# A change to a kernel

A Trainium2 kernel in raw Bass. Each change is traced through the code before it is run; then its result is given, and at the end why.

## The inputs

From the reference program:

~~~python
D_MODEL = 1024
BATCH = 1
SEQ = 512
DEPTH = 1
EPS = 1e-6
N_MOD = 6
CONV_WIDTH = D_MODEL
CONV_KERNEL = 31
MLSTM_HEADS = 4
MLSTM_HEAD_DIM = D_MODEL // MLSTM_HEADS
MLSTM_WIDTH = MLSTM_HEADS * MLSTM_HEAD_DIM
QK_CONV = 4
CHUNK = 64
D_FF = ((8 * D_MODEL + 3 * 256 - 1) // (3 * 256)) * 256
N_GLU = 2 * CONV_WIDTH
N_QK = 2 * MLSTM_WIDTH
N_V = MLSTM_WIDTH
N_O = MLSTM_WIDTH
N_IF = 2 * MLSTM_HEADS
N_MERGE = 2 * D_MODEL
N_IN = N_GLU + N_QK + N_V + N_O + N_IF + N_MERGE
IN_SPLITS = (N_GLU, N_GLU + N_QK, N_GLU + N_QK + N_V, N_GLU + N_QK + N_V + N_O,
             N_GLU + N_QK + N_V + N_O + N_IF)
F_BIAS_OFFSET = N_GLU + N_QK + N_V + N_O + MLSTM_HEADS
PLE_DIM = 256
D_MIX = D_MODEL
RET_HEADS = 4
RET_HEAD_DIM = 128
RET_WIDTH = RET_HEADS * RET_HEAD_DIM
RET_CHUNK = 128
MLA_HEADS = 8
MLA_NOPE_DIM = 64
MLA_ROPE_DIM = 32
MLA_QK_DIM = MLA_NOPE_DIM + MLA_ROPE_DIM
MLA_V_DIM = 64
MLA_WIDTH = MLA_HEADS * MLA_V_DIM
MLA_Q_LORA = 384
MLA_KV_LORA = 256
def setup_inputs(seed=0):
    out = dict(first_inputs(seed))
    for name, value in second_inputs(seed + 1).items():
        if name != "x":
            out[name + "_2"] = value
    return out
def setup_inputs(seed=0):
    import zlib
    import numpy as np
    out = dict(_drawn_inputs(seed))
    spreads = {}
    factors = {'conv_dw_b': 7.233,
     'conv_ln_b': 8.0,
     'b_conv_pw': 8.0,
     'qk_conv_b': 8.0,
     'mlstm_norm_g': 3.301,
     'mla_q_norm_2': 6.58,
     'mla_kv_norm_2': 4.16,
     'ple_norm_2': 3.585,
     'b_ple_gate_2': 8.0,
     'ret_gn_w_2': 8.0}
    for name, (base, spread) in spreads.items():
        noise = np.random.default_rng([zlib.crc32(name.encode()), seed]).standard_normal(out[name].shape)
        drawn = base * np.exp(spread * noise) if base else spread * noise
        out[name] = __import__('jax').numpy.asarray(drawn.astype(out[name].dtype))
    for name, factor in factors.items():
        out[name] = (out[name] * factor).astype(out[name].dtype)
    return out
~~~

## The kernel

This version passes the check below. Parts that the changes do not touch are left out, as marked.

~~~python
from contextlib import ExitStack
import numpy as np
import concourse.bass as bass
from concourse import mybir
ALU = mybir.AluOpType
ACT = mybir.ActivationFunctionType
AX = mybir.AxisListType
F32 = mybir.dt.float32
F32R = mybir.dt.float32r
I32 = mybir.dt.int32
D, S, T = 1024, 512, 4
NF = 2816
# ... lines 13 to 32 left out
class Engine:
    def __init__(self, sem):
        self.sem, self.n, self.items, self.waited = sem, 0, [], {}
    def wait(self, after):
# ... lines 37 to 42 left out
        sem, value = after
        if self.waited.get(sem, 0) < value:
            self.waited[sem] = value
            self.items.append(lambda e: e.wait_ge(sem, value))
    def do(self, issue, after=None, mark=True):
# ... lines 48 to 52 left out
        sem = self.sem
        self.items.append(lambda e: issue(e).then_inc(sem, 1))
        return (sem, self.n)
    def last(self):
        return (self.sem, self.n)
class Queue:
    def __init__(self, engine):
        self.engine, self.total = engine, {}
    def load(self, sem, out, in_, after=None):
        self.engine.wait(after)
        self.total[sem] = self.total.get(sem, 0) + 16
        self.engine.items.append(lambda e: e.dma_start(out, in_).then_inc(sem, 16))
        return (sem, self.total[sem])
class Slots:
    def __init__(self, n):
        self.free = [(i, []) for i in range(n)]
    def take(self):
        return self.free.pop(0)
    def give(self, i, after):
        self.free.append((i, after))
def program(nc, A, out):
    ctx = ExitStack()
    with ctx:
        def sem(name):
            return ctx.enter_context(nc.semaphore(name))
        base = 16512
        def at(name, off, shape, dt=F32):
            return nc.alloc_sbuf_tensor_at(name, shape, dt, offset=base + off)
        P_ = [ctx.enter_context(nc.psum_tensor(f"bank{i}", [128, 512], F32)) for i in range(8)]
        o = 0
        XT = at("XT", o, [128, 8, S]); o += 16384
        HH = at("HH", o, [128, 8, S], F32R)
        FFO = at("FFO", o, [128, 8, S]); o += 16384
        HL = at("HL", o, [128, 8, S], F32R); o += 16384
        NRAW, NSPL = 4, 3
        RAW = [at(f"raw{i}", o + 4096 * i, [128, 1024]) for i in range(NRAW)]; o += 4096 * NRAW
        SPH = [at(f"sph{i}", o + 4096 * i, [128, 1024], F32R) for i in range(NSPL)]; o += 4096 * NSPL
        SPL = [at(f"spl{i}", o + 4096 * i, [128, 1024], F32R) for i in range(NSPL)]; o += 4096 * NSPL
        V_ = at("vecs", o, [128, NVEC]); o += (NVEC * 4 + 31) // 32 * 32
        C_ = at("consts", o, [128, NCONST]); o += (NCONST * 4 + 31) // 32 * 32
# ... lines 93 to 95 left out
        MOD = at("mod", o, [128, 48]); o += 192
        XP = at("xpad", o, [128, 2, 516])
        TRIG = at("trig", o, [128, 4, S]); o += 4128
        HT = at("htok", o, [128, 4, 258]); o += 4128
        MROW = at("mrow", o, [4, S]); o += 2048
        NT = 6
        RROW = at("rrow", o, [128, S]); o += 2048
        TMP = [at(f"tmp{i}", o + 2048 * i, [128, S]) for i in range(NT)]; o += 2048 * NT
        B = o
        MH = at("midh", B, [128, NFT, S], F32R)
        ML = at("midl", B + NFT * 2048, [128, NFT, S], F32R)
        CP = at("convin", B, [128, 8, 542])
        GC = at("gconv", B, [128, 8, S])
        CO = at("convout", B + 17344, [128, 8, S])
        VT = at("vtok", B + 33728, [128, T, 4, 257])
        QK = at("qk", B + 50176, [128, 2, 4, S])
        HM = at("hm", B + 66560, [128, 8, S])
        SC = at("sc", B + 82944, [128, 1280])
        VB = at("vbias", B + 82944, [128, 1024])
        SEL = at("sel", B + 88064, [4, 4, 128])
        ADA = [at(f"ada{i}", B + 33728 + 8192 * i, [128, 8, 256]) for i in range(6)]
        ROWS = [at(f"row{i}", B + 50176 + 2048 * i, [4, S]) for i in range(4)]
# ... lines 118 to 141 stand in the diff
        PTL = at("ptl", B + 8192, [128, 2, S], F32R)
        EE = at("ee", B + 16384, [128, 8, S])
        print('free', 229368 - base - B - 90112)
        assert base + B + 90112 <= 229368, base + B + 90112
        pe, act, dve, pool, sp = (Engine(sem(n)) for n in ("s_pe", "s_act", "s_dve", "s_pool", "s_sp"))
        loads = Queue(sp)
        s_raw = [sem(f"s_raw{i}") for i in range(NRAW)]
        s_ada = [sem(f"s_ada{i}") for i in range(6)]
        s_out = sem("s_out")
        def once(name, out_, in_, after=None):
            return loads.load(sem(name), out_, in_, after)
        def mm(out_, l, r, start, stop, after=None, mark=False):
            return pe.do(lambda e: e.matmul(out_, l, r, start=start, stop=stop), after, mark)
        def tr(out_, in_, ident, after=None, mark=False):
            return pe.do(lambda e: e.transpose(out_, in_, ident), after, mark)
        def ac(out_, in_, f, after=None, bias=0.0, scale=1.0, accum=None):
            if accum is not None:
                return act.do(lambda e: e.activation(out_, in_, f, bias=bias, scale=scale, accum_out=accum), after)
            return act.do(lambda e: e.activation(out_, in_, f, bias=bias, scale=scale), after)
        def tt(out_, a, b, op, after=None, eng=None):
            return (eng or dve).do(lambda e: e.tensor_tensor(out_, a, b, op), after)
        def ts(out_, a, s1, s2, op0, op1=None, after=None, eng=None):
            if op1 is None:
                return (eng or dve).do(lambda e: e.tensor_scalar(out_, a, s1, None, op0), after)
            return (eng or dve).do(lambda e: e.tensor_scalar(out_, a, s1, s2, op0, op1), after)
        def stt(out_, a, s1, b, op0, op1, after=None):
            return dve.do(lambda e: e.scalar_tensor_tensor(out_, a, s1, b, op0, op1), after)
        def cp(out_, a, after=None, eng=None):
            return (eng or dve).do(lambda e: e.tensor_copy(out_, a), after)
        def setv(out_, v, after=None, eng=None):
            return (eng or pool).do(lambda e: e.memset(out_, v), after)
        def recip(out_, a, after=None):
            return dve.do(lambda e: e.reciprocal(out_, a), after)
        def always(tok):
            return lambda k: tok
        def by_tile(toks):
            return lambda k: toks[k]
        done_already = always([None, None])
        def bstat(out_, a, after=None):
            return dve.do(lambda e: e.bn_stats(out_, a), after)
        def baggr(out_, a, after=None):
            return dve.do(lambda e: e.bn_aggr(out_, a), after)
        def rmax(out_, a, after=None):
            return dve.do(lambda e: e.tensor_reduce(out_, a, AX.X, ALU.max), after)
        def scan(out_, a, b, first, op0, op1, after=None):
            return dve.do(lambda e: e.tensor_tensor_scan(out_, a, b, first, op0, op1), after)
        def vec(name, i, p=slice(0, 128)):
            return V_[p, VEC[name] + i:VEC[name] + i + 1]
        def const(name, p=slice(0, 128)):
            return C_[p, CONST[name]:CONST[name] + 1]
        IDENT = C_[:, 0:128]
        MBIG = C_[:, 128:256]
        MNEG = C_[:, 256:384]
        main, misc, tmp = Slots(4), Slots(4), Slots(NT)
        def mbank():
            i, t = misc.take()
            return 4 + i, P_[4 + i], t
        def mgive(i, t):
            misc.give(i - 4, t)
        def fence():
            return [pe.last(), act.last(), dve.last(), pool.last()]
        class Weights:
# ... lines 204 to 209 left out
            def load(self):
                n = self.loaded
                if n >= len(self.plan):
                    return
                name, tile, first, size = self.plan[n]
                src = A[name][tile, :, first:first + size]
                self.raw_tok[n] = loads.load(s_raw[n % NRAW], RAW[n % NRAW][:, 0:size], src, self.raw_after[n % NRAW])
                self.loaded += 1
# ... lines 218 to 220 left out
            def split(self):
                n = self.cut
                size = self.plan[n][3]
                raw, hi, lo = RAW[n % NRAW][:, 0:size], SPH[n % NSPL][:, 0:size], SPL[n % NSPL][:, 0:size]
                a = ac(hi, raw, ACT.Copy, [self.raw_tok[n], self.spl_after[n % NSPL]])
                b = tt(lo, raw, hi.bitcast(F32), ALU.subtract, [a, self.raw_tok[n], self.spl_after[n % NSPL]],
                       eng=lo_engine[0])
# ... lines 228 to 231 left out
            def ready(self, eng=None):
                was = lo_engine[0]
                lo_engine[0] = eng or was
                while self.cut < min(self.finished + NSPL, len(self.plan)):
                    self.split()
                lo_engine[0] = was
            def take(self, name, tile, first, size):
                self.seen.append((name, tile, first, size))
                n = self.used
                self.used += 1
                if not self.plan:
                    return n, SPH[n % NSPL][:, 0:size], SPL[n % NSPL][:, 0:size], None
                self.ready()
                return n, SPH[n % NSPL][:, 0:size], SPL[n % NSPL][:, 0:size], self.spl_tok[n]
            def done(self, n, tok):
# ... lines 247 to 249 left out
        held = {}
        W = Weights(A["plan"])
        side, spare, rate, due = [], [], [0, 0], [0.0]
        def step(n=1):
            for _ in range(n):
                while side:
                    if next(side[0], True):
                        side.pop(0)
                        continue
                    break
        def flush():
            while side:
                step()
# ... lines 263 to 267 left out
        def gemm(src, tile_no, kt, hi, lo, after, evac):
            b, free = main.take()
            k0 = 0
            while k0 < kt:
                kn = min(CHUNK, kt - k0)
                n, wh, wl, wt = W.take(src, tile_no, k0 * 128, kn * 128)
                for k in range(kn):
                    q, kk = slice(k * 128, (k + 1) * 128), k0 + k
                    mm(P_[b][:], wh[:, q], hi(kk), kk == 0, False, [wt, free, after(kk)[0]])
                    mm(P_[b][:], wl[:, q], hi(kk), False, False)
                    if k in (3, 7):
                        between()
                for k in range(kn):
                    q, kk = slice(k * 128, (k + 1) * 128), k0 + k
                    t = mm(P_[b][:], wh[:, q], lo(kk), False, kk == kt - 1, [after(kk)[1]], mark=(k == kn - 1))
                W.done(n, t)
                k0 += kn
                if k0 < kt:
                    between()
            held["bank"] = b
            freed = evac(P_[b], t)
# ... lines 289 to 295 stand in the diff
                n, wh, wl, wt = W.take(src, tile_no, 0, 1024)
                group.append((b, free, n, wh, wl, wt, evac, then))
            last = {}
            for k in range(9):
                if feed:
                    feed(k)
                for b, free, n, wh, wl, wt, _, _ in group:
                    if k < 8:
                        q = slice(k * 128, (k + 1) * 128)
                        mm(P_[b][:], wh[:, q], hi(k), k == 0, False, [wt, free, after(k)[0]])
                        mm(P_[b][:], wl[:, q], hi(k), False, False)
                    if k:
                        q = slice((k - 1) * 128, k * 128)
                        last[n] = mm(P_[b][:], wh[:, q], lo(k - 1), False, k == 8, [after(k - 1)[1]], mark=(k == 8))
                    if k == 8:
                        W.done(n, last[n])
            W.ready(dve)
            if hook:
                hook()
# ... lines 315 to 348 left out
        def scratch(n):
            if small[0] + n > 256:
                small[0] = 0
            a = small[0]
            small[0] += n
            return SM[:, a:a + n]
        kept = [0]
        def keepc(n):
            kept[0] += n
            assert kept[0] <= 176
            return KEEP[:, kept[0] - n:kept[0]]
        def rsqrt_cols(src, n, scale, after):
            v, q, r = scratch(n), scratch(n), scratch(n)
            t = ts(v, src, scale, EPS, ALU.mult, ALU.add, after)
            t = ac(q, v, ACT.Sqrt, t)
            return r, recip(r, q, t)
        class SumSq:
# ... lines 366 to 376 left out
            def columns(self):
                b, bank, free = mbank()
                for t in range(T):
                    tok = mm(bank[:, t:t + 1], TMP[self.a][:, t * 128:(t + 1) * 128], ONES[:, 0:1], True, True,
                             [self.t, free, ones], mark=(t == T - 1))
                tmp.give(self.a, [tok])
                return bank[:, 0:T], tok, b
        def spread(r, after):
            i, free = tmp.take()
            b, bank, bfree = mbank()
            for t in range(T):
                q = slice(t * 128, (t + 1) * 128)
                d = ts(TMP[i][:, q], IDENT, r[:, t:t + 1], None, ALU.mult, after=[after, free, cst])
                tok = mm(bank[:, q], ONES[:], TMP[i][:, q], True, True, [d, bfree], mark=(t == T - 1))
            tmp.give(i, [tok])
            return b, bank, tok
# ... lines 393 to 397 left out
        def cut(x, hi, lo, after, shift=None, scale=None, eng=None):
# ... lines 399 to 412 left out
        def normed(x, n, scale, rows, after, hi, lo, shift=None):
            b, bank, rt = rows
            out_ = [[None, None] for _ in range(n)]
            js = [None] * n
            last = [None]
# ... lines 418 to 447 left out
        def ada_load(n, after=None):
# ... lines 449 to 492 left out
        h_tok = []
# ... lines 494 to 547 left out
        b, bank, rt = rows
# ... lines 549 to 562 left out
        hi, lo = (lambda k: HH[:, k, :]), (lambda k: HL[:, k, :])
# ... lines 564 to 601 left out
        gemms([job for i in range(8) for job in glu(i)], hi, lo, by_tile(h_tok), feed=mod_feed)
# ... lines 603 to 619 left out
            def evac(t, bank, tok):
                dst = VT[:, t, 2 * blk:2 * blk + 2, 0:256]
                c = tt(dst, bank[:].rearrange("p (a b) -> p a b", a=2),
                       VB[:, blk * 512:(blk + 1) * 512].rearrange("p (a b) -> p a b", a=2), ALU.add,
                       [tok, vb_tok, f])
                v_tok.append(c)
                return [c]
            gemm_tok("w_v", blk, 8, hi, lo, done_already, evac)
        IR, LF, BR, CR = ROWS
# ... lines 629 to 705 left out
        def attend(h, qk_done):
# ... lines 707 to 757 left out
            for t in range(T):
                z_ = bstat(st6[:, 6 * t:6 * t + 6], HT[:, t, 0:256], ht[t])
            for t in range(T):
                z_ = baggr(ag[:, 2 * t:2 * t + 2], st6[:, 6 * t:6 * t + 6], z_)
# ... lines 762 to 769 left out
            rr, d5 = rsqrt_cols(w_, 4, 1.0, d4)
            d6 = tt(u_, r_, rr, ALU.mult, [d5, d2])
            for t in range(T):
                d7 = ts(HT[:, t, 0:256], HT[:, t, 0:256], agv[:, t, 0:1], u_[:, t:t + 1], ALU.subtract, ALU.mult,
# ... lines 774 to 777 left out
            for d_ in range(2):
                b_, bk, free = mbank()
                for t in range(T):
                    tk_ = tr(bk[:, t * 128:(t + 1) * 128], HT[:, t, d_ * 128:(d_ + 1) * 128], IDENT, [d7, free],
                             mark=(t == 3))
# ... lines 783 to 796 left out
        z_tok = [None] * 8
        def gate_mul(bname, boff):
            def make(i):
                def evac(bank, t):
                    j, free = tmp.take()
                    a = ac(TMP[j][:], bank[:], ACT.Sigmoid, [t, free], bias=vec(bname, boff + i))
                    c = tt(HM[:, i, :], HM[:, i, :], TMP[j][:], ALU.mult, [a, hm_tok[i]])
                    hm_tok[i] = c
                    tmp.give(j, [c])
                    return [a]
                return evac
            return make
        mk = gate_mul("b_o", 0)
# ... lines 810 to 814 left out
        rate[1] = 2.15
        mk = gate_mul("b_mg", 8)
# ... lines 817 to 821 left out
        j0, free = tmp.take()
# ... lines 823 to 826 left out
            def evac(bank, t_):
                gc_tok[i] = ac(GC[:, i, :], bank[:], ACT.Sigmoid, [t_, f], bias=vec("b_mg", i))
                return [gc_tok[i]]
            return evac
        def layer_norm(t):
# ... lines 832 to 852 left out
            b, bank, rt = spread(r, ct_)
            for z in range(8):
                c = tt(CO[:, z, :], CO[:, z, :], bank[:], ALU.mult, [rt, conv_tok[z]])
                s_ = ac(CO[:, z, :], CO[:, z, :], ACT.Silu, c, bias=vec("ln_b", z), scale=vec("ln_g", z))
# ... lines 857 to 865 left out
        z_tok, jobs = [], []
        for i in range(8):
            def evac(bank, t_, i=i):
                j, free = tmp.take()
                a = stt(TMP[j][:], bank[:], vec("b_pw", i), GC[:, i, :], ALU.add, ALU.mult, [t_, gc_tok[i], free])
                c = tt(TMP[j][:], TMP[j][:], HM[:, i, :], ALU.add, [a, hm_tok[i]])
                z_ = cut(TMP[j][:], HH[:, i, :], HL[:, i, :], [c, f])
                tmp.give(j, z_)
                z_tok.append(z_)
                return [a]
            jobs.append(("w_pw", i, evac, None))
        gemms(jobs, lambda k: AH[:, k, :], lambda k: AL[:, k, :], by_tile(a_tok))
        x_tok = [xt] * 8
        rate[:] = [0, 0]
        lo_engine[0] = dve
        ss = SumSq()
        def out_evac(i):
            def evac(bank, t_):
                x_tok[i] = stt(XT[:, i, :], bank[:], MOD[:, 16 + i:17 + i], XT[:, i, :], ALU.mult, ALU.add,
                               [t_, x_tok[i], modb])
# ... lines 886 to 892 stand in the diff
        ggt = tt(gg, V_[:, VEC["g_fin"]:VEC["g_fin"] + 8], V_[:, VEC["g_pre"]:VEC["g_pre"] + 8], ALU.mult, vecs)
        def ffn_up(tiles, h_tok, f, rows=None, hook=None):
            mid, jobs = [], []
            def part(i):
                pend = {}
                def keep(bank, t):
                    j, free = tmp.take()
                    if rows is None:
                        pend["a"] = ac(TMP[j][:], bank[:], ACT.Silu, [t, free])
                        freed = pend["a"]
                    else:
                        freed = tt(TMP[j][:], bank[:], RROW[:], ALU.mult, [t, free, rows[0]])
                        pend["a"] = ac(TMP[j][:], TMP[j][:], ACT.Silu, freed)
                    pend["j"] = j
                    return [freed]
                def evac(bank, t):
                    j = pend["j"]
                    b = c = tt(TMP[j][:], TMP[j][:], bank[:], ALU.mult, [t, pend["a"]])
                    if rows is not None:
                        c = tt(TMP[j][:], TMP[j][:], RROW[:], ALU.mult, c)
                    z_ = cut(TMP[j][:], MH[:, i, :], ML[:, i, :], [c, f], eng=pool if rows is not None else None)
                    tmp.give(j, z_)
                    mid.append(z_)
                    return [b]
                return [(*tiles(i, 0), keep, None), (*tiles(i, 1), evac, None)]
            for i in range(NFT):
                jobs += part(i)
# ... lines 920 to 925 stand in the diff
        trig = []
        def rotary():
            j, free = tmp.take()
            posi = TMP[j][:].bitcast(I32)
            pt = once("l_pos", posi, A["pos"].broadcast_to([128, S]), free)
            k, free2 = tmp.take()
            yield
            pf = cp(TMP[k][:], posi, [pt, free2])
            kk = TMP[j][:]
            u = pf
            f = fence()
            for z, (inv, sg) in enumerate((("invr", "sgr"), ("invm", "sgm"))):
                ang = TRIG[:, 2 * z, :]
                t = ts(ang, TMP[k][:], const(inv), None, ALU.mult, after=[pf, f, cst])
                for m in (2048.0, 1.0):
                    u = ts(kk, ang, 1.0 / (m * 2 * np.pi), MAGIC, ALU.mult, ALU.add, [t, u])
                    u = ts(kk, kk, MAGIC, None, ALU.subtract, after=u)
                    for cc in (TWO_PI_1, TWO_PI_2, TWO_PI_3):
                        t = stt(ang, kk, -cc * m, ang, ALU.mult, ALU.add, [u, t])
# ... lines 945 to 948 left out
                s_ = ac(sn, ang, ACT.Sin, [t, f])
                s_ = ac(sn, sn, ACT.Copy, s_, scale=const(sg))
# ... lines 951 to 961 left out
        h_tok = []
        def down_evac(i):
            def evac(bank, t_):
# ... lines 965 to 972 left out
                return [x_tok[i]]
            return evac
        side.append(rotary())
        rate[0] = 1
        for i in range(8):
            gemm("w_down1", i, NFT, lambda k: MH[:, k, :], lambda k: ML[:, k, :], by_tile(mid), down_evac(i))
        flush()
        rate[0] = 1
        RCOL = keepc(4)
        rrow = [None]
        def final_rows():
            c1, t1, b1 = ss1.columns()
            c2, t2, b2 = ss2.columns()
            r1, t1 = rsqrt_cols(c1, T, 1.0 / D, t1)
            mgive(b1, [t1])
            v = scratch(4)
            t = tt(v, r1, r1, ALU.mult, t1)
            v2 = scratch(4)
            t = tt(v2, v, c2, ALU.mult, [t, t2])
# ... lines 992 to 1016 stand in the diff
            def evac(bank, t):
                a = tt(dst, bank[:], RROW[:], ALU.mult, [t, f, rrow[0]])
                toks.append(a)
                ss.add(dst, a, eng=pool)
                return [a]
            return evac
        for i in range(3):
            gemm(W2, 12 + i, 8, hi, lo, by_tile(h_tok), scaled(CQ[:, i, :], cq_tok, ssq))
        for i in range(2):
            gemm(W2, 15 + i, 8, hi, lo, by_tile(h_tok), scaled(CKV[:, i, :], ckv_tok, sskv))
        def rope_rows(dst, bank, after):
            j, free = tmp.take()
            k, free2 = tmp.take()
            a = tt(TMP[j][64:96, :], bank[64:96, :], COSM[64:96, :], ALU.mult, [after, trig, free])
            b = tt(TMP[k][64:96, :], bank[96:128, :], SINM[96:128, :], ALU.mult, [after, trig, free2])
            c = tt(dst, TMP[j][64:96, :], TMP[k][64:96, :], ALU.add, [a, b])
            tmp.give(j, [c])
            tmp.give(k, [c])
            return [a, b], c
        def evac_kr(bank, t):
            ab, c = rope_rows(KR[64:96, :], bank, [t, f])
# ... lines 1038 to 1147 stand in the diff
                ab, c = rope_rows(QH[64:96, i, :], bank, [t, f2, a])
# ... lines 1149 to 1156 stand in the diff
                b = cp(KH[0:64, 2 * i + 1, :], bank[64:128, :], [t, f, a])
                kh_tok.extend([a, b])
# ... lines 1159 to 1177 stand in the diff
            q = slice(t * 128, (t + 1) * 128)
            b_, bk, free = mbank()
            m0 = mm(bk[:, 0:wdt], QH[:, h, q], KH[:, h, 0:wdt], True, True, [qh_tok[h], kh_tok, free], mark=True)
            m0 = tt(bk[:, q], bk[:, q], MNEG, ALU.add, m0)
            mx, nmx = scratch(1), scratch(1)
            m1 = rmax(mx, bk[:, 0:wdt], m0)
# ... lines 1184 to 1190 stand in the diff
            h, t = divmod(n, T)
            wdt = (t + 1) * 128
            j = st_[n]["j"]
            b_, bk, free = mbank()
            for k in range(t + 1):
                tk_ = tr(bk[:, k * 128:(k + 1) * 128], TMP[j][:, k * 128:(k + 1) * 128], IDENT,
# ... lines 1197 to 1235 stand in the diff
        toks = []
        def branch(dst, gname, ss, f):
            def make(i):
                def evac(bank, t):
                    a = ss.add(bank[:], t, eng=pool if i < 7 else None)
                    toks.append(ts(dst[:, i, :], bank[:], vec(gname, i), None, ALU.mult, after=[a, t, f]))
                    return [toks[-1]]
                return evac
            return make
        def join(src, b, bank, rt, then, later):
            last = [None]
            def first(i):
                j, free = tmp.take()
                t = last[0] = tt(TMP[j][:], src[:, i, :], bank[:], ALU.mult, [rt, toks[i], free])
                x_tok[i] = tt(XT[:, i, :], XT[:, i, :], TMP[j][:], ALU.add, [t, x_tok[i]])
                tmp.give(j, [x_tok[i]])
                then(i, t)
            in_turn(8, first, later)
# ... lines 1254 to 1264 stand in the diff
                a = ac(EE[:, i, :], bank[:], ACT.Copy, [t, f])
                e_tok.append(a)
                sse.add(EE[:, i, :], a, eng=pool)
                return [a]
            gemm("w_pp", i, 2, lambda k: PTH[:, k, :], lambda k: PTL[:, k, :], by_tile(ptok), evac)
        f3 = fence()
        for i in range(3):
            e_gemm(i)
        c, t, b = ssm.columns()
        r, t = rsqrt_cols(c, T, 1.0 / D, t)
        mgive(b, [t])
        for i in range(3, 8):
            e_gemm(i)
        espill = loads.load(sem("l_es"), A["e_scratch"], EE[:], e_tok)
        f = [fence(), espill]
        ss = SumSq()
        h_tok = []
# ... lines 1282 to 1291 left out
        def ffn_rows():
# ... lines 1293 to 1295 left out
            b, bank, rt = spread(r, t)
# ... lines 1297 to 1305 left out
        toks = []
        mk = branch(FFO, "g_pof", ssf, f)
        for i in range(8):
            gemm("w_down", i, NFT, lambda k: MH[:, k, :], lambda k: ML[:, k, :], by_tile(mid), mk(i))
        ereload = loads.load(sem("l_er"), EE[:], A["e_scratch"], fence())
        x2 = []
        def last(i, t):
            x2.append([ac(HH[:, i, :], XT[:, i, :], ACT.Copy, [x_tok[i], t]), None])
        def last_lo(i):
            x2[i][1] = tt(HL[:, i, :], XT[:, i, :], HH[:, i, :].bitcast(F32), ALU.subtract, [x2[i][0], x_tok[i]],
                          eng=None if i % 3 == 0 else pool)
        W.ready()
        join(FFO, *rows_of(ssf, D), last, last_lo)
        def e_rows():
            b, bank, rt = spread(ECOL, ect[0])
# ... lines 1321 to 1323 left out
        jobs = []
        for i in range(8):
            def evac(bank, t, i=i):
                j, free = tmp.take()
                a = ac(TMP[j][:], bank[:], ACT.Sigmoid, [t, free], bias=vec("b_pg", i))
                c = tt(TMP[j][:], TMP[j][:], EE[:, i, :], ALU.mult, [a, e_tok[i]])
                c = tt(XT[:, i, :], XT[:, i, :], TMP[j][:], ALU.add, [c, x_tok[i]])
                tmp.give(j, [c])
                loads.load(s_out, out[:, i, :], XT[:, i, :], c)
                return [a]
            jobs.append(("w_pg", i, evac, None))
        gemms(jobs, hi, lo, by_tile(x2), hook=e_rows)
        sp.wait((s_out, loads.total[s_out]))
        seen = W.seen
# ... lines 1338 to 1341 left out
        def _(e):
# ... lines 1343 to 1345 left out
        def _(e):
# ... lines 1347 to 1349 left out
        def _(e):
# ... lines 1351 to 1353 left out
        def _(e):
# ... lines 1355 to 1357 left out
        def _(e):
# ... lines 1359 to 1371 left out
def layout(x):
# ... lines 1373 to 1386 left out
    o["w_out"] = _tiles(x["w_out"][0])
# ... lines 1388 to 1392 left out
    kr = w2[:, 2688:2720]
# ... lines 1394 to 1399 left out
    o["w_o"] = _tiles(x["w_o_2"][0])
# ... lines 1401 to 1439 left out
    rd = [np.where(diff >= 0, np.exp(np.maximum(diff, 0) * lg[h]), 0.0) * 128.0 ** -0.5 for h in range(4)]
    o["ret_decay"] = np.ascontiguousarray(np.stack(rd, axis=1).astype(f))
    return o
def declare(nc, arrays, plan):
    A = {n: nc.dram_tensor(f"in_{n}", a.shape, mybir.dt.from_np(a.dtype), kind="ExternalInput").ap()
         for n, a in arrays.items()}
    A["plan"] = plan
    A["e_scratch"] = nc.dram_tensor("e_scratch", (128, 8, S), F32, kind="Internal").ap()
# ... lines 1448 to 1459 left out
~~~

## The check

Each version is built for the chip and then run in the instruction-level simulator with its race detector on. The run must end, and the outputs must be finite and agree with the reference within bounds. A version can fail by a data race, a semaphore race, a deadlock, NaN or inf, wrong values, a read of memory that it has not written, or a refusal by the build. The simulator fills memory that was never written with NaN and refuses most reads of bytes that still belong to an earlier tile.

## Change 1, to the kernel above

~~~diff
--- before.py
+++ after.py
@@ -118,24 +118,25 @@
         ROWC = at("rowc", B + 66560, [4, 10, 128])
         AH = at("ah", B + 33728, [128, 8, S], F32R)
         AL = at("al", B + 33728 + 16384, [128, 8, S], F32R)
-        RQ = at("rq", B, [128, 4, S])
-        RK = at("rk", B + 8192, [128, 4, S])
-        RV = at("rv", B + 16384, [128, T, S])
-        SRG = at("srg", B + 24576, [128, 4, S])
-        RD = at("rd", B + 32768, [128, 4, S])
-        RY = at("ry", B + 40960, [128, T, S])
-        SC2 = [at("sc2", B + 49152, [128, 1280]), at("sc3", B + 54272, [128, 1280])]
-        CQ = at("cq", B + 54272, [128, 3, S])
-        CKV = at("ckv", B + 60416, [128, 2, S])
-        KVH = at("kvh", B + 64512, [128, 2, S], F32R)
-        KVL = at("kvl", B + 68608, [128, 2, S], F32R)
-        KR = at("kr", B + 72704, [128, S])
-        CQH = at("cqh", B + 74752, [128, 3, S], F32R)
-        CQL = at("cql", B + 74752 + 6144, [128, 3, S], F32R)
         QH = at("qh", B, [96, 8, S])
+        CQ = at("cq", B, [128, 3, S])
+        CKV = at("ckv", B + 6144, [128, 2, S])
         KH = at("kh", B + 16384, [96, 8, S])
         VM = at("vm", B + 32768, [128, T, S])
         MO = at("mo", B + 40960, [128, T, S])
+        CQH = at("cqh", B + 40960, [128, 3, S], F32R)
+        CQL = at("cql", B + 47104, [128, 3, S], F32R)
+        PTM = at("ptm", B + 49152, [128, 1280])
+        SC2 = at("sc2", B + 54272, [128, 1280])
+        KVH = at("kvh", B + 53248, [128, 2, S], F32R)
+        KR = at("kr", B + 59392, [128, S])
+        RV = at("rv", B + 61440, [128, T, S])
+        RQ = at("rq", B + 69632, [128, 2, S])
+        RK = at("rk", B + 73728, [128, 2, S])
+        RG = at("rg", B + 69632, [128, 4, S])
+        KVL = at("kvl", B + 77824, [128, 2, S], F32R)
+        RY = at("ry", B + 77824, [128, T, S])
+        RD = at("rd", B + 86016, [128, 2, S])
         MIXO = at("mixo", B + 54272, [128, 8, S])
         PTS = at("pts", B, [128, 2, S])
         PTH = at("pth", B + 4096, [128, 2, S], F32R)
@@ -289,7 +290,7 @@
             if freed is not None:
                 main.give(b, freed)
             between()
-        def gemms(jobs, hi, lo, after, together=3, hook=None, feed=None):
+        def gemms(jobs, hi, lo, after, together=2, hook=None, feed=None):
             group = []
             for src, tile_no, evac, then in jobs[:together]:
                 b, free = main.take()
@@ -886,7 +887,7 @@
                 ss.add(XT[:, i, :], x_tok[i])
                 return [x_tok[i]]
             return evac
-        gemms([("w_out", i, out_evac(i), None) for i in range(8)], hi, lo, by_tile(z_tok))
+        gemms([("w_out", i, out_evac(i), None) for i in range(8)], hi, lo, by_tile(z_tok), 0)
         gffn = keepc(8)
         gf = stt(gffn, MOD[:, 32:40], 1.0, V_[:, VEC["g_ffn"]:VEC["g_ffn"] + 8], ALU.add, ALU.mult, [modb])
         gg = keepc(8)
@@ -920,6 +921,7 @@
             gemms(jobs, hi, lo, by_tile(h_tok), hook=hook)
             return mid
         f = fence()
+        W.ready()
         h_tok = normed(lambda i: XT[:, i, :], 8, lambda i: gffn[:, i:i + 1], rows_of(ss, D), [x_tok, gf],
                        hi, lo, lambda i: MOD[:, 24 + i:25 + i])
         mid = ffn_up(lambda i, z: ("w_up1", i + z * NFT), h_tok, f)
@@ -992,25 +994,31 @@
             mgive(b2, [t])
             r2, t = rsqrt_cols(v2, T, 1.0 / D, t)
             t = tt(RCOL, r1, r2, ALU.mult, t)
+            yield
+            yield
             b, bank, rt = spread(RCOL, t)
             rrow[0] = [cp(RROW[:], bank[:], rt), t]
             mgive(b, [rrow[0][0]])
             s_ = tt(SINR, SINR, RROW[:], ALU.mult, [rrow[0], trig])
             trig.extend([s_, tt(COSR, COSR, RROW[:], ALU.mult, [rrow[0], trig])])
+            yield
             b, bank, rt = spread(r1, t1)
             for i in range(8):
                 x_tok[i] = stt(XT[:, i, :], XT[:, i, :], vec("g_fin", i), bank[:], ALU.mult, ALU.mult,
                                [x_tok[i], h_tok, rt])
-            mgive(b, [x_tok[7]])
+                if i == 7:
+                    mgive(b, [x_tok[7]])
+                yield
         W2 = "w_in2"
         f = fence()
-        rd_tok = once("l_rd", RD[:], A["ret_decay"], f)
-        rv_tok, srg_tok, cq_tok, ckv_tok, rq_tok, rk_tok = [], [], [], [], [], []
+        s_rd = [sem("s_rd0"), sem("s_rd1")]
+        rd_tok = [loads.load(s_rd[h], RD[:, h, :], A["ret_decay"][:, h, :], f) for h in range(2)]
+        rv_tok, cq_tok, ckv_tok, rq_tok, rk_tok = [], [], [], [], []
         def evac_rv(t, bank, tok):
-            if t == 0:
-                final_rows()
             rv_tok.append(ac(RV[:, t, :], bank[:], ACT.Copy, [tok, f, rrow[0]], scale=RCOL[:, t:t + 1]))
             return [rv_tok[-1]]
+        side.append(final_rows())
+        rate[:] = [1, 0]
         gemm_tok("w_rv", 0, 8, hi, lo, lambda k: h_tok[k], evac_rv)
         ssq, sskv = SumSq(), SumSq()
         def scaled(dst, toks, ss):
@@ -1038,110 +1046,41 @@
             held["kr"] = tt(KR[64:96, :], KR[64:96, :], RROW[64:96, :], ALU.mult, c)
             return ab
         gemm("w_kr", 0, 8, hi, lo, by_tile(h_tok), evac_kr)
-        def rope_full(dst, toks):
+        def rope_full(dst, toks, h):
             def evac(bank, t):
                 j, free = tmp.take()
                 k, free2 = tmp.take()
                 a = tt(TMP[j][:], bank[:], COSR, ALU.mult, [t, trig, free])
                 b0 = tt(TMP[k][0:64, :], bank[64:128, :], SINR[64:128, :], ALU.mult, [t, free2])
                 b1 = tt(TMP[k][64:128, :], bank[0:64, :], SINR[0:64, :], ALU.mult, [t, free2])
-                c = tt(dst, TMP[j][:], TMP[k][:], ALU.add, [a, b0, b1, f], eng=pool)
+                c = tt(dst, TMP[j][:], TMP[k][:], ALU.add, [a, b0, b1, f, score_tok[h - 2] if h > 1 else None], eng=pool)
                 tmp.give(j, [c])
                 tmp.give(k, [c])
                 toks.append(c)
                 return [a, b0, b1]
             return evac
-        def srg_evac(i):
-            def evac(bank, t):
-                j, free = tmp.take()
-                a = tt(TMP[j][:], bank[:], RROW[:], ALU.mult, [t, free])
-                srg_tok.append(ac(SRG[:, i, :], TMP[j][:], ACT.Silu, [a, f]))
-                tmp.give(j, [srg_tok[-1]])
-                return [a]
-            return evac
         cqs, ckvs = [], []
-        def latent_norms():
-            for ss_, n, name, src, toks, h_, l_, dst in (
-                    (ssq, 3, "g_q", CQ, cq_tok, CQH, CQL, cqs), (sskv, 2, "g_kv", CKV, ckv_tok, KVH, KVL, ckvs)):
-                c, t, b = ss_.columns()
-                r, t = rsqrt_cols(c, T, 1.0 / (128 * n), t)
-                mgive(b, [t])
-                yield
-                dst += normed(lambda i: src[:, i, :], n, lambda i: vec(name, i), spread(r, t), [toks, f],
-                              lambda i: h_[:, i, :], lambda i: l_[:, i, :])
-                yield
-        side.append(latent_norms())
-        for i in range(4):
-            gemm(W2, i, 8, hi, lo, by_tile(h_tok), rope_full(RQ[:, i, :], rq_tok))
-            gemm(W2, 4 + i, 8, hi, lo, by_tile(h_tok), rope_full(RK[:, i, :], rk_tok))
+        def latent_norm(ss_, n, name, src, toks, h_, l_, dst):
+            yield
+            c, t, b = ss_.columns()
+            r, t = rsqrt_cols(c, T, 1.0 / (128 * n), t)
+            mgive(b, [t])
+            yield
+            yield
+            dst += normed(lambda i: src[:, i, :], n, lambda i: vec(name, i), spread(r, t), [toks, f],
+                          lambda i: h_[:, i, :], lambda i: l_[:, i, :])
+        def rotated(h):
+            gemm(W2, h, 8, hi, lo, by_tile(h_tok), rope_full(RQ[:, h % 2, :], rq_tok, h))
+            gemm(W2, 4 + h, 8, hi, lo, by_tile(h_tok), rope_full(RK[:, h % 2, :], rk_tok, h))
+        side.append(latent_norm(ssq, 3, "g_q", CQ, cq_tok, CQH, CQL, cqs))
+        side.append(latent_norm(sskv, 2, "g_kv", CKV, ckv_tok, KVH, KVL, ckvs))
+        rotated(0)
         flush()
-        for i in range(4):
-            gemm(W2, 8 + i, 8, hi, lo, by_tile(h_tok), srg_evac(i))
-        fm = fence()
-        yb = [main.take() for _ in range(T)]
-        stats, aggs = scratch(96), scratch(32)
-        ytok = [None] * T
-        rsc = [None] * 4
-        rused = [fm, fm]
-        def ret_scores(h):
-            off, rsc[h] = 0, []
-            for k in range(T):
-                wdt = (T - k) * 128
-                b_, bk, free = mbank()
-                st = mm(bk[:, 0:wdt], RK[:, h, k * 128:(k + 1) * 128], RQ[:, h, k * 128:512], True, True,
-                        [rq_tok[h], rk_tok[h], free], mark=True)
-                x_ = tt(SC2[h % 2][:, off:off + wdt], bk[:, 0:wdt], RD[:, h, 0:wdt], ALU.mult,
-                        [st, rd_tok, rused[h % 2]])
-                mgive(b_, [x_])
-                rsc[h].append((x_, off))
-                off += wdt
-        def ret_values(h):
-            for t in range(T):
-                for k in range(t + 1):
-                    x_, off = rsc[h][k]
-                    c0 = off + (t - k) * 128
-                    pt = mm(P_[yb[t][0]][:, h * 128:(h + 1) * 128], SC2[h % 2][:, c0:c0 + 128],
-                            RV[:, k, h * 128:(h + 1) * 128], k == 0, k == t, [x_, rv_tok, yb[t][1]], mark=(k == t))
-                ytok[t] = pt
-            rused[h % 2] = pt
-        ret_scores(0)
-        for h in range(1, 4):
-            ret_scores(h)
-            ret_values(h - 1)
-        ret_values(3)
-        f2 = fence()
-        for t in range(T):
-            bk = P_[yb[t][0]]
-            for h in range(4):
-                n = 4 * t + h
-                z_ = bstat(stats[:, 6 * n:6 * n + 6], bk[:, h * 128:(h + 1) * 128], ytok[t])
-        for n in range(16):
-            z_ = baggr(aggs[:, 2 * n:2 * n + 2], stats[:, 6 * n:6 * n + 6], z_)
-        av = aggs.rearrange("p (n two) -> p n two", two=2)
-        rr, d5 = rsqrt_cols(av[:, :, 1], 16, 1.0, z_)
-        for t in range(T):
-            for h in range(4):
-                n = 4 * t + h
-                d7 = ts(RY[:, t, h * 128:(h + 1) * 128], P_[yb[t][0]][:, h * 128:(h + 1) * 128], av[:, n, 0:1],
-                        rr[:, n:n + 1], ALU.subtract, ALU.mult, after=[d5, fm])
-            main.give(yb[t][0], [d7])
-        mix_tok = []
-        def ret_out():
-            for h in range(4):
-                b_, bk, free = mbank()
-                for t in range(T):
-                    tk_ = tr(bk[:, t * 128:(t + 1) * 128], RY[:, t, h * 128:(h + 1) * 128], IDENT, [d7, free],
-                             mark=(t == 3))
-                j, freej = tmp.take()
-                c = stt(TMP[j][:], bk[:], vec("ret_g", h), SRG[:, h, :], ALU.mult, ALU.mult, [tk_, srg_tok, freej])
-                mgive(b_, [c])
-                z_ = cut(TMP[j][:], HH[:, h, :], HL[:, h, :], [c, fm], eng=pool)
-                tmp.give(j, z_)
-                mix_tok.append(z_)
         qh_tok, kh_tok, vm_tok = [], [], []
         cqh, cql = (lambda k: CQH[:, k, :]), (lambda k: CQL[:, k, :])
         kvh, kvl = (lambda k: KVH[:, k, :]), (lambda k: KVL[:, k, :])
         rate[0] = 0
+        f2 = fence()
         for i in range(8):
             def evac(bank, t, i=i):
                 a = ac(QH[0:64, i, :], bank[0:64, :], ACT.Copy, [t, f2])
@@ -1149,8 +1088,6 @@
                 qh_tok.append([a, c])
                 return [a] + ab
             gemm("w_uq", i, 3, cqh, cql, by_tile(cqs), evac)
-        ret_out()
-        f = fence()
         for i in range(4):
             def evac(bank, t, i=i):
                 a = ac(KH[0:64, 2 * i, :], bank[0:64, :], ACT.Copy, [t, f])
@@ -1159,19 +1096,20 @@
                 return [a, b]
             gemm("w_uk", i, 2, kvh, kvl, by_tile(ckvs), evac)
         for h in range(8):
-            kh_tok.append(cp(KH[64:96, h, :], KR[64:96, :], [held["kr"], f]))
+            if h % 2:
+                kh_tok.append(cp(KH[64:96, h, :], KR[64:96, :], [held["kr"], f]))
+            else:
+                kh_tok.append(ac(KH[64:96, h, :], KR[64:96, :], ACT.Copy, [held["kr"], f]))
         def evac_vm(t, bank, tok):
             vm_tok.append(ac(VM[:, t, :], bank[:], ACT.Copy, [tok, f]))
             return [vm_tok[-1]]
         gemm_tok("w_uv", 0, 2, kvh, kvl, by_tile(ckvs), evac_vm)
-        ob = [main.take() for _ in range(T)]
-        RSUM = keepc(32)
+        RSUM, RI = keepc(32), keepc(32)
         scale = 1.0 / float(np.sqrt(96.0))
-        otok = [None] * T
         st_ = [{} for _ in range(32)]
         pt_used = [None] * T
-        PTM = SC2[0]
-        last_f = fence()
+        head = {}
+        mo_tok = [None] * 8
         def mla_scores(n):
             h, t = divmod(n, T)
             wdt = (t + 1) * 128
@@ -1184,7 +1122,7 @@
             m2 = ts(nmx, mx, -scale, None, ALU.mult, after=m1)
             j, freej = tmp.take()
             st_[n]["e"] = ac(TMP[j][:, 0:wdt], bk[:, 0:wdt], ACT.Exp, [m2, freej], bias=nmx, scale=scale,
-                             accum=RSUM[:, 8 * t + h:8 * t + h + 1])
+                             accum=RSUM[:, 4 * h + t:4 * h + t + 1])
             st_[n]["j"] = j
             mgive(b_, [st_[n]["e"]])
         def mla_turn(n):
@@ -1197,39 +1135,127 @@
                          [st_[n]["e"], free], mark=(k == t))
             tmp.give(j, [tk_])
             off = 64 * t * (t + 1)
-            st_[n]["c"] = ac(PTM[:, off:off + wdt], bk[:, 0:wdt], ACT.Copy, [tk_, pt_used[t], last_f])
+            st_[n]["c"] = ac(PTM[:, off:off + wdt], bk[:, 0:wdt], ACT.Copy, [tk_, pt_used[t]])
             mgive(b_, [st_[n]["c"]])
         def mla_values(n):
             h, t = divmod(n, T)
             off = 64 * t * (t + 1)
+            if t == 0:
+                head["b"], head["free"] = main.take()
+            bk = P_[head["b"]]
             for k in range(t + 1):
-                pt = mm(P_[ob[t][0]][:, h * 64:(h + 1) * 64], PTM[:, off + k * 128:off + (k + 1) * 128],
-                        VM[:, k, h * 64:(h + 1) * 64], k == 0, k == t, [st_[n]["c"], vm_tok, ob[t][1]],
+                pt = mm(bk[:, t * 64:(t + 1) * 64], PTM[:, off + k * 128:off + (k + 1) * 128],
+                        VM[:, k, h * 64:(h + 1) * 64], k == 0, k == t, [st_[n]["c"], vm_tok, head["free"]],
                         mark=(k == t))
-            otok[t] = pt
             pt_used[t] = pt
-        for n in range(32 + 3):
-            if n < 32:
-                mla_scores(n)
-            if 2 <= n < 34:
-                mla_turn(n - 2)
-            if n >= 3:
-                mla_values(n - 3)
-        RI = keepc(32)
-        rt = recip(RI, RSUM, [st_[31]["e"], act.last()])
-        for t in range(T):
-            rb = RI[:, 8 * t:8 * t + 8].unsqueeze(2).broadcast_to([128, 8, 64])
-            c = tt(MO[:, t, :].rearrange("p (h d) -> p h d", h=8), P_[ob[t][0]][:].rearrange("p (h d) -> p h d", h=8),
-                   rb, ALU.mult, [rt, otok[t], f])
-            main.give(ob[t][0], [c])
+            if t == 3:
+                rt = recip(RI[:, 4 * h:4 * h + 4], RSUM[:, 4 * h:4 * h + 4], st_[n]["e"])
+                rb = RI[:, 4 * h:4 * h + 4].unsqueeze(2).broadcast_to([128, T, 64])
+                mo_tok[h] = tt(MO[:, :, h * 64:(h + 1) * 64], bk[:, 0:256].rearrange("p (t d) -> p t d", t=T), rb,
+                               ALU.mult, [rt, pt])
+                main.give(head["b"], [mo_tok[h]])
+        ret = {"scored": 0, "done": 0, "values": None}
+        ry_tok, score_tok = [None] * 4, [None] * 4
+        def ret_head(h):
+            off, xs = 0, []
+            for k in range(T):
+                wdt = (T - k) * 128
+                b_, bk, free = mbank()
+                st = mm(bk[:, 0:wdt], RK[:, h % 2, k * 128:(k + 1) * 128], RQ[:, h % 2, k * 128:512], True, True,
+                        [rq_tok[h], rk_tok[h], free], mark=True)
+                x_ = tt(SC2[:, off:off + wdt], bk[:, 0:wdt], RD[:, h % 2, 0:wdt], ALU.mult,
+                        [st, rd_tok[h], ret["values"]])
+                mgive(b_, [x_])
+                xs.append((x_, off))
+                off += wdt
+                if k == 3:
+                    score_tok[h] = st
+                    ret["scored"] = h + 1
+                    if h < 2:
+                        rd_tok.append(loads.load(s_rd[h], RD[:, h, :], A["ret_decay"][:, h + 2, :], x_))
+                yield
+            yb, yfree = main.take()
+            bk = P_[yb]
+            for t in range(T):
+                for k in range(t + 1):
+                    x_, off = xs[k]
+                    c0 = off + (t - k) * 128
+                    pt = mm(bk[:, t * 128:(t + 1) * 128], SC2[:, c0:c0 + 128], RV[:, k, h * 128:(h + 1) * 128],
+                            k == 0, k == t, [x_, rv_tok, yfree], mark=(k == t))
+                if t in (1, 2):
+                    yield
+            ret["values"] = pt
+            stats, aggs = scratch(24), scratch(8)
+            for t in range(T):
+                z_ = bstat(stats[:, 6 * t:6 * t + 6], bk[:, t * 128:(t + 1) * 128], pt)
+            for t in range(T):
+                z_ = baggr(aggs[:, 2 * t:2 * t + 2], stats[:, 6 * t:6 * t + 6], z_)
+            av = aggs.rearrange("p (n two) -> p n two", two=2)
+            rr, d5 = rsqrt_cols(av[:, :, 1], T, 1.0, z_)
+            for t in range(T):
+                d7 = ts(RY[:, t, h * 128:(h + 1) * 128], bk[:, t * 128:(t + 1) * 128], av[:, t, 0:1],
+                        rr[:, t:t + 1], ALU.subtract, ALU.mult, after=[d5])
+            main.give(yb, [d7])
+            ry_tok[h] = d7
+            ret["done"] = h + 1
+        def attention():
+            current = None
+            n = 0
+            while n < 35 or ret["done"] < 4:
+                if n < 32:
+                    mla_scores(n)
+                if 2 <= n < 34:
+                    mla_turn(n - 2)
+                if 3 <= n < 35:
+                    mla_values(n - 3)
+                n += 1
+                if current is None and ret["done"] < 4 and len(rk_tok) > ret["done"]:
+                    current = ret_head(ret["done"])
+                if current is not None and next(current, True):
+                    current = None
+                yield
+        side.append(attention())
+        rate[0] = 1
+        for h in range(1, 4):
+            while h > 1 and ret["scored"] < h - 1:
+                step()
+            rotated(h)
+        fm_ = None
+        rg_tok = []
+        def srg_evac(i):
+            def evac(bank, t):
+                j, free = tmp.take()
+                a = tt(TMP[j][:], bank[:], RROW[:], ALU.mult, [t, free])
+                s_ = ac(TMP[j][:], TMP[j][:], ACT.Silu, a)
+                b_, bk, free2 = mbank()
+                for z in range(T):
+                    tk_ = tr(bk[:, z * 128:(z + 1) * 128], RY[:, z, i * 128:(i + 1) * 128], IDENT, [ry_tok[i], free2],
+                             mark=(z == 3))
+                rg_tok.append(stt(RG[:, i, :], bk[:], vec("ret_g", i), TMP[j][:], ALU.mult, ALU.mult,
+                                  [tk_, s_, score_tok]))
+                mgive(b_, [rg_tok[-1]])
+                tmp.give(j, [rg_tok[-1]])
+                return [a]
+            return evac
+        for i in range(4):
+            while ret["done"] < (4 if i == 0 else i + 1):
+                step()
+            gemm(W2, 8 + i, 8, hi, lo, by_tile(h_tok), srg_evac(i))
+        flush()
+        fm = fence()
+        W.ready()
+        mix_tok = [cut(RG[:, h, :], HH[:, h, :], HL[:, h, :], [rg_tok[h], fm], eng=pool if h % 2 else None)
+                   for h in range(4)]
         for i in range(4):
             b_, bk, free = mbank()
             for t in range(T):
-                tk_ = tr(bk[:, t * 128:(t + 1) * 128], MO[:, t, i * 128:(i + 1) * 128], IDENT, [c, free], mark=(t == 3))
+                tk_ = tr(bk[:, t * 128:(t + 1) * 128], MO[:, t, i * 128:(i + 1) * 128], IDENT,
+                         [mo_tok[2 * i], mo_tok[2 * i + 1], free], mark=(t == 3))
             a = ac(HH[:, 4 + i, :], bk[:], ACT.Copy, [tk_, fm])
             z_ = tt(HL[:, 4 + i, :], bk[:], HH[:, 4 + i, :].bitcast(F32), ALU.subtract, [a, tk_])
             mgive(b_, [z_])
             mix_tok.append([a, z_])
+        rate[0] = 0
         f = fence()
         pt = once("l_pt", PTS[:], A["pT"], f)
         ptok = []
@@ -1254,11 +1280,10 @@
             mgive(b, [last[0]])
         ssm, sse = SumSq(), SumSq()
         mk = branch(MIXO, "g_post", ssm, f)
-        for i in range(8):
-            gemm("w_o", i, 8, hi, lo, by_tile(mix_tok), mk(i))
-            if i == 3:
-                for z in range(2):
-                    ptok.append(cut(PTS[:, z, :], PTH[:, z, :], PTL[:, z, :], [pt, f]))
+        def p_parts():
+            for z in range(2):
+                ptok.append(cut(PTS[:, z, :], PTH[:, z, :], PTL[:, z, :], [pt, f]))
+        gemms([("w_o", i, mk(i), p_parts if i == 3 else None) for i in range(8)], hi, lo, by_tile(mix_tok))
         e_tok = []
         def e_gemm(i):
             def evac(bank, t):
~~~

### Trace

1. Hunks, in order.
   - Layout: QH/CQ/CKV, KH, VM, MO/CQH/CQL, PTM, SC2/KVH, KR, RV, RQ/RK/RG, KVL/RY and RD move. RQ, RK and RD shrink to two heads, SRG goes, RG and PTM are new.
   - `gemms`: `together` 3 to 2; the `w_out` call passes 0.
   - A `W.ready()` before `normed` of the first FFN.
   - `final_rows` becomes a generator; RD loads use `s_rd[0..1]`; `srg_tok` goes.
   - `rope_full` gains `h` and a `score_tok` wait; `latent_norms` is split in two; the retention block is replaced by `ret_head`.
   - `f = fence()` before KH goes; KH's rotary rows alternate ACT and DVE.
   - RSUM/RI index becomes `4*h+t`; one main bank per MLA head; `last_f` goes.
   - `attention` is a side generator; the srg GEMMs come after it; mix cuts read RG.
   - `w_o` goes through `gemms` with `p_parts` as `then`.

2. Byte ranges from B: QH 0–16384, CQ 0–6144, CKV 6144–10240, KH 16384–32768, VM 32768–40960, MO 40960–49152, CQH 40960–47104, CQL 47104–53248, PTM 49152–54272, KVH 53248–57344, SC2 54272–59392, KR 59392–61440, RV 61440–69632, RQ 69632–73728, RK 73728–77824, RG 69632–77824, KVL 77824–81920, RY 77824–86016, RD 86016–90112. The end is exactly the asserted 90112. Overlaps to test: QH/CQ/CKV, MO/CQH/CQL, PTM/CQL/KVH, SC2/KVH, RY/KVL, RG/RQ/RK.

3. Does QH overwrite CQ or CKV early? Both norms are drained by `flush()` after `rotated(0)`, then `f2 = fence()` collects PE, ACT, DVE and Pool. The QH writes wait `f2`, directly or through `[t, f2, a]`. Closed by `f2`.

4. KH and VM now wait the old `f`, taken after `w_down1`. Which buffer used 16384–40960 in between? None in the new map; only MH, whose readers precede `f`. Removing the later fence drops no needed order.

5. PTM without `last_f`: `st_[n]["c"]` waits `tk_`, a transpose that PE issued after `w_uq` and `w_uv`. The Trainium skill states that matmuls start and complete in program order, so CQL and KVH have been read. SC2: `x_` waits `st`, also issued after `w_uv`. MO: the multiply waits `pt`, later than `w_uq`. RY: `d7` follows `bstat` on DVE, which waited `pt`, later than the `w_uv` reads of KVL. All four overlaps close through PE.

6. RQ/RK reuse. For h=2 the slot is 0; the writer waits `score_tok[0]`. Is that None when the evacuation is built? `while h > 1 and ret["scored"] < h - 1: step()` forces scored ≥ 1 first. For h=3, scored ≥ 2 gives `score_tok[1]`. `st` at k=3 is the last of four score matmuls, so earlier reads are done. Head entry needs `len(rk_tok) > ret["done"]`, so `rq_tok[h]` and `rk_tok[h]` exist. RG writes wait all four `score_tok`, non-None because `ret["done"]` is 4 by then.

7. RD: the first loads reach 16 on each semaphore. Head 0's last `x_` has waited `rd_tok[0]`; only then does SP issue the reload of head 2, reaching 32. `rd_tok` then has indices 2 and 3 appended in head order. The wait for 16 is passed before the second increments start, so no increment can stand in for another. SP stalls on `x_`, but every operand `x_` needs was issued earlier in build order, as was each other token; no cycle forms.

8. PSUM slots. At most one GEMM bank, one MLA head bank and one retention bank are held: 3 of 4 main. Score, transpose and decay banks are taken and given within one segment; `final_rows` holds one misc bank across yields, of 4. TMP: three MLA slots within a segment, or two between segments plus two in rope: at most 4 of 6; `ssq` and `sskv` are released by their `columns()` before attention starts.

9. Accumulation in a shared bank: the head bank receives t=0..3 at columns `t*64`, each group closed (k==t) before the next starts. A later `start` clears bits for the whole bank, but the skill's PSUM page says data stays, and finished groups do not accumulate again. The retention bank is alike at `t*128`, yields falling only between groups. DVE reads each bank only after its last `pt`, so there is no collision.

10. MLA normalisation: RSUM columns `4h..4h+3` are written by exps n=4h..4h+3; `recip` at t=3 waits `st_[n]["e"]`, the last of them on ACT, which is strict FIFO. Views are [128,4,64] on all three sides, one PSUM input. PTM slots wait `pt_used[t]`. Right for n=0, n=15 and n=31; value steps end at n=34, and the loop continues until `ret["done"]` is 4.

11. Retention: offsets are 0, 512, 896, 1152, total 1280. For t=2, k=1: c0 = 512+128 = 640, within that 384-wide block. SC2 reuse waits `ret["values"]`. RY columns `h*128` are transposed under `ry_tok[i]`. Four heads take 44 scratch columns each plus 64 for MLA, 240 of 256. A wrapped column last read by an ACT exp is rewritten after DVE has waited on that head's `e` through `recip`. Closed.

12. `final_rows` timing: `evac_rv` reads `rrow[0]`, set in the third segment. If the first evacuation were built earlier, RCOL would be read with no wait. The `between` calls in `gemm_tok` and the body of `between` are left out, so this cannot be settled. w_rv has 8 k-tiles of 512 columns, several weight chunks, which leaves room for three steps. Later users are safer: six GEMMs pass before rope, each visibly calling `between` three times with 8 k-tiles; eleven yields fit, given one step per call. XT updates wait `h_tok`.

13. HH/HL: srg GEMMs read them last; `fm = fence()` follows `flush()`, and every cut and copy waits `fm`. MO transposes wait both heads' `mo_tok`. Pool reads RG in SBUF, which is legal. PTS, MIXO and EE wait the following `f`.

14. `gemms` with 0: the group is empty, the nine trips do nothing, `W.ready(dve)` runs. The code that handles `then` and the remaining jobs is left out; `p_parts` takes no arguments, and PTS is covered by `[pt, f]`. Two-job groups hold two of three split slots. The weight plan is recorded by `W.seen`, so the new order follows it.

15. No printed line shows a fault. The remaining doubt is the unseen stepping in step 12 and the `then` convention in step 14. The riskiest new access is RY over KVL; `bstat` waiting `pt` closes it. The forecast is a pass.

Verdict before the run: it passes the check (chance of passing: 77 in 100).

### Result

The version passed the check.

## Why change 1 passed

A near version failed with a data race:

~~~text
RaceCondition: Serialization hazard (Pool instruction with Q7 core 4 reading SBUF partitions 64-79 then Pool instruction with Q7 core 0 reading SBUF partitions 64-79): the earlier instruction is Pool instruction #121 and engine Pool is only synchronized with Pool instructions through #119 when the current instruction issues; two Q7 cores both reading, or both writing, the same 16 SBUF partitions at the same time can corrupt data and hang the Pool engine (seen on trn2 hardware). Make the Pool engine wait for the earlier instruction's completion before it issues the current one.
Earlier instruction:
[cut]
~~~

From that version to this one:

~~~diff
--- before.py
+++ after.py
@@ -1097,5 +1097,8 @@
             gemm("w_uk", i, 2, kvh, kvl, by_tile(ckvs), evac)
         for h in range(8):
-            kh_tok.append(cp(KH[64:96, h, :], KR[64:96, :], [held["kr"], f], eng=pool if h > 1 else None))
+            if h % 2:
+                kh_tok.append(cp(KH[64:96, h, :], KR[64:96, :], [held["kr"], f]))
+            else:
+                kh_tok.append(ac(KH[64:96, h, :], KR[64:96, :], ACT.Copy, [held["kr"], f]))
         def evac_vm(t, bank, tok):
             vm_tok.append(ac(VM[:, t, :], bank[:], ACT.Copy, [tok, f]))
~~~

The near version differs only in the rotary copy into `KH[64:96, h, :]`. In the near version, heads above 1 ran it on Pool through `eng=pool if h > 1 else None`. Its operands start at partition 64, so its Q7 core 0 serves 64-79. In a Pool instruction starting at 0, core 4 serves those partitions.

The message reports that pair: #121 reads with core 4, then a later instruction reads with core 0, while Pool is synchronized only through #119. The message does not name the lines. The later instruction is one of the Pool copies, since only they differ and no other printed Pool operand starts at 64; the first is at h = 2. The earlier is likely a start-0 add or cut, such as `rope_full`'s `eng=pool` add. The copy's waits, `[held["kr"], f]`, name a DVE token and the old fence, both taken before #121 was issued, so neither covers #121.

The deciding rule comes from the message: two cores must not both read the same 16 partitions unless Pool waits. The Trainium skill's GPSIMD page adds that consecutive Pool instructions are no barrier between cores.

The passing version keeps odd heads on DVE and gives even heads to `ac(KH[64:96, h, :], KR[64:96, :], ACT.Copy, ...)`. No printed Pool operand then starts at 64. The layout reuse holds through PE order, `f2` and `score_tok`.

The trace in hindsight. Step 1 is false in one detail: it lists QH, KH, VM and MO among the buffers that move, but their lines are unchanged in the diff; no later step rests on it. Steps 2 to 7 carried the forecast: the byte map ends at 90112, and the overlaps close through `f2`, later PE tokens, `score_tok` and the `rd_tok` reloads.

The trace listed the alternating ACT and DVE copies in step 1 but never tested engine choice against Pool's core mapping, which the near version shows to be a live risk.

Step 12 rested on left-out stepping and a guess about w_rv's chunks; step 14 rested on unseen `then` handling. The pass settles both for this build in the simulator. Nothing was run on a chip.

To carry over. When small copies on a partition slice are spread over engines, check any given to Pool for a start partition that differs from neighbouring Pool instructions, and for a wait on those instructions' completion.
